# A change to a kernel

A Trainium2 kernel in Tile. Each change is traced through the code before it is run; then its result is given, and at the end why.

## The inputs

From the reference program:

~~~python
D_MODEL = 1024
BATCH = 1
SEQ = 256
DEPTH = 1
GRID_W = 64
CTX_LEN = 256
EPS = 1e-6
GLA_HEADS = 4
GLA_DK = 64
GLA_DV = 128
GLA_RANK = 16
GLA_TAU = 16.0
GLA_CHUNK = 64
GLA_QK_W = GLA_HEADS * GLA_DK
GLA_V_W = GLA_HEADS * GLA_DV
MLA_HEADS = 8
MLA_Q_RANK = 256
MLA_KV_RANK = 128
MLA_NOPE = 64
MLA_ROPE = 32
MLA_V = 64
MLA_QK = MLA_NOPE + MLA_ROPE
MLA_SCALE = MLA_QK ** -0.5
ROPE_BASE = 10000.0
Q_BLOCK = 128
N_EXPERTS = 32
TOP_K = 4
D_FF = 1024
SWIGLU_LIMIT = 7.0
SWIGLU_ALPHA = 1.702
IN_SPLITS = (GLA_QK_W, GLA_QK_W, GLA_V_W, GLA_V_W, GLA_RANK, GLA_RANK,
             MLA_Q_RANK, MLA_KV_RANK, MLA_ROPE, D_MODEL, D_MODEL)
D_IN = sum(IN_SPLITS)
kernel_name = "hybrid_gla_mla_moe_diffusion_block"
~~~

The reference program's inputs, by name, type and shape:

~~~text
x: float32 [1, 256, 1024]
c: float32 [1, 1024]
ctx: float32 [1, 256, 1024]
c_ctx: float32 [1024]
w_mod: float32 [1, 1024, 6144]
b_mod: float32 [1, 6144]
g_pre_mix: float32 [1, 1024]
g_post_mix: float32 [1, 1024]
g_pre_ffn: float32 [1, 1024]
g_post_ffn: float32 [1, 1024]
w_in: float32 [1, 1024, 4032]
gla_w_a2_f: float32 [1, 16, 256]
gla_b_a_f: float32 [1, 256]
gla_w_a2_b: float32 [1, 16, 256]
gla_b_a_b: float32 [1, 256]
gla_g_norm: float32 [1, 128]
mla_g_q: float32 [1, 256]
mla_w_uq: float32 [1, 256, 768]
mla_g_kv: float32 [1, 128]
mla_w_uk: float32 [1, 128, 512]
mla_w_uv: float32 [1, 128, 512]
w_br_gla: float32 [1, 512, 1024]
w_br_mla: float32 [1, 512, 1024]
w_out: float32 [1, 1024, 1024]
router_w: float32 [1, 1024, 32]
router_b: float32 [1, 32]
w_gate: float32 [1, 32, 1024, 1024]
b_gate: float32 [1, 32, 1024]
w_up: float32 [1, 32, 1024, 1024]
b_up: float32 [1, 32, 1024]
w_down: float32 [1, 32, 1024, 1024]
b_down: float32 [1, 32, 1024]
~~~

## The kernel

This version passes the check below. Parts that the changes do not touch are left out, as marked.

~~~python
from contextlib import ExitStack
import concourse.bass as bass
import concourse.tile as tile
from concourse import mybir
from concourse.bass import ds, ts
from concourse._compat import with_exitstack
F32 = mybir.dt.float32
F32R = mybir.dt.float32r
BF16 = mybir.dt.bfloat16
I32 = mybir.dt.int32
U32 = mybir.dt.uint32
AF = mybir.ActivationFunctionType
ALU = mybir.AluOpType
PSUM = bass.MemoryType.PSUM
D = 1024
EPS = 1e-6
NE = 32
SLOTS = 64
MORE = 32
EB = 2
LIMIT = 7.0
# ... lines 22 to 28 stand in the diff
_PC = [("gpre", 8), ("bsh", 8), ("bsc", 8), ("gpref", 8), ("bshf", 8), ("bscf", 8), ("gq", 2), ("gkv", 1),
       ("gnorm", 1)]
def _cols(table):
    at, n = {}, 0
    for name, w in table:
        at[name] = (n, w)
        n += w
    return at, n
CST, CST_N = _cols(_CST)
TAB, TAB_N = _cols(_TAB)
PC, PC_N = _cols(_PC)
class Ring:
    def __init__(self, nc, sources, follow=None):
        self.nc, self.sources, self.follow = nc, sources, follow
        self.pools, self.slots = [], 0
        self.loaded, self.issued, self.taken, self.freed = {}, 0, 0, 0
        self.order, self.last = [], None
    def add(self, pool, tag, bufs, times=1):
        self.order += [(pool, tag, bufs)] * times
        self.slots = len(self.order)
    def pump(self, most=None):
        last = min(len(self.sources), self.freed + self.slots, self.issued + (most or len(self.sources)))
        while self.issued < last:
            i = self.issued
            pool, tag, bufs = self.order[i % self.slots]
            shape, src = self.sources[i]
            t = pool.tile([128, 4096], F32, tag=tag, bufs=bufs, name=f"w{i}")
            v = t.rearrange("p (a b) -> p a b", a=shape[0])
            for part, at in src if isinstance(src, list) else [(src, slice(None))]:
                dma = self.nc.sync.dma_start(v[:, at], part)
                if self.follow and i < self.slots:
                    self.follow(dma, self.last)
                self.last = dma
            self.loaded[i] = v
            self.issued += 1
    def take(self):
        v = self.loaded.pop(self.taken)
        self.taken += 1
        return v
    def done(self, n=1):
        self.freed += n
        self.pump()
class Slots:
# ... lines 72 to 75 left out
    def pump(self, most=None):
        left = []
        waiting = set(self.busy)
        for name, tag, shape, src in self.plan:
            if tag in waiting or most == 0:
                waiting.add(tag)
                left.append((name, tag, shape, src))
                continue
            if most:
                most -= 1
            waiting.add(tag)
            self.busy.add(tag)
            t = self.pool.tile([128, 4096], F32, tag=tag, name=name)
            v = t.rearrange("p (a b) -> p a b", a=shape[0])
            for part, at in src if isinstance(src, list) else [(src, slice(None))]:
                self.last[name] = self.nc.sync.dma_start(v[at], part)
            self.views[name], self.slot[name] = v, tag
        self.plan = left
    def take(self, name):
        return self.views.pop(name)
    def done(self, name):
        self.busy.discard(self.slot[name])
        self.pump()
@with_exitstack
def block_kernel(ctx: ExitStack, tc: tile.TileContext, a, out):
    nc = tc.nc
    def pool(name, **kw):
        cm = tc.tile_pool(name=name, bufs=1, **kw)
        return cm, cm.__enter__()
    def close(cm):
        cm.__exit__(None, None, None)
# ... lines 107 to 112 stand in the diff
    wm_r = a["w_mod"].rearrange("(p j) (m n) -> p j m n", p=128, m=6)
    every = slice(None)
    def mod_src(r):
        for c in range(4):
            j = slice(2 * c, 2 * c + 2)
            if r == 0:
                yield ((8, 512), a["w_mod_a"][c])
            elif r == 1:
                yield ((2, 2048), wm[:, j, 3072:5120])
            else:
                yield ((2, 2048), [(wm_r[:, j, 2 + 3 * i], (every, every, ts(i, 1024))) for i in range(2)])
    loads = {}
    for g, r in (("a", 0), ("f", 1), ("g", 2)):
        for c, m in enumerate(mod_src(r)):
            loads[f"{g}{c}"] = m
    for i in range(8):
        loads[f"p{i}"] = ((8, 512), a["w_in"][i])
    loads["p0"] = ((8, 512), [])
    loads["b"] = ((4, 1024), [(a["b_gu"].rearrange("k p n -> p k n"), (slice(0, 96), slice(0, 2)))])
    for n in ("w_br_mla", "w_br_gla"):
# ... lines 133 to 135 left out
    plan = [tuple(x.split(":")) for x in PLAN.split()]
    ring = Slots(nc, ring_a, [(n, "wa" + t, *loads[n]) for n, t in plan])
# ... lines 138 to 143 left out
    for e in range(NE):
        for n in ("w_gate", "w_up", "w_down"):
            for c in range(2):
# ... lines 147 to 149 left out
                elif e == NE - 1 and n == "w_up":
                    shape, w = rows_of(a[n][e], c)
                    src.append((shape, [(w[:, ds(q, 1)], ds(q, 1)) for q in range(4)]))
# ... lines 153 to 155 left out
    def ahead(pool, tag, dma):
        moe.add(pool, tag, 1)
        moe.last = dma
        moe.pump(1)
# ... lines 160 to 162 left out
        o, w = PC[name]
        return pc[:, o:o + w]
    def mm(o, l, r, start, stop):
        nc.tensor.matmul(o, l, r, start=start, stop=stop)
    def mm3(o, l, r, start, stop):
        mm(o, l[0], r[0], start, False)
        mm(o, l[0], r[1], False, False)
        mm(o, l[1], r[0], False, stop)
    def rstd(dst, ss, n):
        nc.vector.tensor_scalar(dst, ss, 1.0 / n, EPS, op0=ALU.mult, op1=ALU.add)
        nc.gpsimd.tensor_tensor(dst, dst, C("nhalf")[:, :dst.shape[1]], op=ALU.pow)
    ps_cm, ps = pool("ps", space=PSUM, side="right")
    psz_cm, psz = pool("psz", space=PSUM)
    def zbank(name, shape=(128, 512)):
        return psz.tile(list(shape), F32, tag="z", bufs=4, name=name)
    def bank(name, shape=(128, 512)):
        return ps.tile(list(shape), F32, tag="b", bufs=3, name=name)
    def mbank(name, shape=(128, 512)):
# ... lines 181 to 187 stand in the diff
            return cst[:, o:o + w]
        o, w = TAB[name]
# ... lines 190 to 225 stand in the diff
    nc.vector.memset(zb, 0.0)
    nc.vector.memset(cz, 0.0)
    csig = hxp.tile([128, 8, 2], F32, name="csig")
    nc.scalar.activation(csig, cc, AF.Sigmoid)
    nc.vector.tensor_mul(cz[:, :, 0:2], cc, csig)
    one = const.tile([128, 32], F32, name="one")
    nc.vector.memset(one, 1.0)
    sums = {}
    def mod_part(name, jj, done=True):
        if not sums:
            t = ring_z.tile([128, 4096], F32, tag="wz0", name="sums")
            sums.update(f=t[:, :2048], g=t[:, 2048:])
        c, acc, first = int(name[1]), sums[name[0]], name[1] == "0" and jj == 0
        if jj == 0:
            sums[name] = ring.take(name)
        w = sums[name][:, jj]
        for n in range(2):
            v, to = w[:, ts(n, 1024)], acc[:, ts(n, 1024)]
            nc.scalar.activation(to if first else v, v, AF.Identity, scale=cz[:, 2 * c + jj, 0:1])
            if not first:
                nc.gpsimd.tensor_add(to, to, v)
        if jj == 1 and done:
            ring.done(name)
# ... lines 249 to 251 left out
    def mod_cols(pm, ms, streams, bsh, bsc, gain, mk):
# ... lines 253 to 256 left out
        for jj in range(4):
            nc.tensor.transpose(pt[:, jj], ms[:, ts(jj, 128)], C("ident"))
# ... lines 259 to 270 left out
    def split(src, p, tag, bufs=2, w=1024):
        shape = list(src.shape)
        n = 1
        for k in shape[1:]:
            n *= k
        hi, lo = (p.tile([128, w], F32R, tag=tag + t, bufs=bufs, name=tag + t)[:, :n] for t in "hl")
        if len(shape) == 3:
            hi = hi.rearrange("p (a b) -> p a b", a=shape[1])
            lo = lo.rearrange("p (a b) -> p a b", a=shape[1])
        nc.scalar.copy(hi, src)
        nc.vector.tensor_sub(lo, src, hi.bitcast(F32))
        return hi, lo
# ... lines 283 to 289 left out
    for s in range(4):
        junk = hs[s // 2][1][:, 4 * (s % 2):4 * (s % 2) + 4].rearrange("p a b -> p (a b)")
# ... lines 292 to 294 left out
    def xnT(i, j, n):
        t = gv.rearrange("p a (b c) -> p (a b) c", b=2)[:, j:] if i == 0 else \
            (zk if j >= 4 else dna.rearrange("p (a b) -> p a b", a=4))[:, j % 4:]
# ... lines 298 to 316 left out
    def pair_mods_parts(q):
        w = ring.take(f"a{q}")
# ... lines 319 to 322 left out
        ring.done(f"a{q}")
# ... lines 324 to 336 left out
    def pair_h(q):
        j = 2 * q
        for i in range(2):
            x32 = xnT(i, j, 2)
            t = h32[i] = hxp.tile([128, 2, 256], F32, tag="h32", bufs=2, name=f"h32_{i}{j}")
            A, B = (m[:, i, j:j + 2] for m in (mA, mB))
            nc.vector.tensor_scalar(t[:, 0], x32[:, 0], A[:, 0:1], B[:, 0:1], op0=ALU.mult, op1=ALU.add)
            nc.scalar.activation(t[:, 1], x32[:, 1], AF.Identity, bias=B[:, 1:2], scale=A[:, 1:2])
        for i in range(2):
            hi, lo = (v[:, j:j + 2] for v in hs[i])
            nc.scalar.copy(hi, h32[i])
            nc.vector.tensor_sub(lo, h32[i], hi.bitcast(F32))
# ... lines 349 to 353 left out
    def pair_w(q):
        hi, lo = (wsp.tile([128, 2, 512], F32R, tag="ws" + t, bufs=2, name="ws" + t) for t in "hl")
        for jj in range(2):
            nc.scalar.copy(hi[:, jj], w0[:, 2 * q + jj])
            nc.vector.tensor_sub(lo[:, jj], w0[:, 2 * q + jj], hi[:, jj].bitcast(F32))
        parts[q] = hi, lo
    def pair_z(q, which=(0, 1)):
        for jj in which:
            k = 2 * q + jj
            h = [[v[:, k] for v in hl] for hl in hs]
            wk = [v[:, jj] for v in parts[q]]
            for i in range(2):
                mm3(pza[:, i], [v[:, :128] for v in wk], h[i], k == 0 and i == 0, k == 7 and i == 1)
            for s in range(4):
                n = pd[s].shape[1]
                mm3(pd[s], [v[:, ts(s % 2, 128)] for v in h[s // 2]], [v[:, 128:128 + n] for v in wk],
                    k == 0 and s < 3, k == 7 and s != 2)
    pair_mods(0)
    warm0(8)
# ... lines 373 to 379 stand in the diff
    nc.sync.dma_start(rows.rearrange("(g r) n -> g r n", g=4)[:, 0], a["rows_b"])
    wuk = zkT.rearrange("p a b -> p (a b)")
    for t, n in ((wuk, "w_uk"), (a2, "a2")):
        nc.sync.dma_start(t, a[n])
    pair_w(0)
    pair_h(1)
    pair_z(0)
    pair_w(1)
    m = pair_mods_parts(2)
    next(m)
    pair_z(1, [0])
    next(m)
    pair_h(2)
    pair_z(1, [1])
    pair_w(2)
    nc.sync.dma_start(tab, a["tab"])
    m = pair_mods_parts(3)
    next(m)
# ... lines 398 to 403 left out
    ring.done("p0")
    close(x_cm)
    mla_cm, mla = pool("mla", side="right", reuse_waits="tile")
    wuqs = {}
    def load_uq(pr):
        wuqs[pr] = mla.tile([128, 2, 256], F32, tag="wuq", bufs=2, name=f"wuq{pr}")
        nc.scalar.dma_start(wuqs[pr], a["w_uq"][pr])
    wuv = mla.tile([128, 512], F32, tag="pe", bufs=3, name="wuv")
# ... lines 412 to 414 left out
    zr = mla.tile([128, 512], F32, tag="pe", bufs=3, name="zr")
    nc.gpsimd.memset(zr[0:64], 0.0)
    nc.vector.tensor_copy(za, pza.rearrange("p a b -> p (a b)"))
    nc.gpsimd.memset(za[32:33], 1.0)
    nc.vector.tensor_mul(zr[64:128], za[64:128], C("tabk")[64:128])
    dn = [dna[:, 384 * s:384 * s + 384] if s < 2 else dna[:, 512 + 128 * s:640 + 128 * s] for s in range(4)]
    sd = ptile("sd", [128, 8])
    rd = ptile("rd", [128, 8])
    for s in range(4):
        nc.scalar.activation(dn[s][:, :128], pd[s][:, :128], AF.Square, accum_out=sd[:, s:s + 1])
        if s < 2:
            nc.scalar.activation(dn[s][:, 128:384], pd[s][:, 128:384], AF.Square, accum_out=sd[:, 4 + s:5 + s])
# ... lines 427 to 429 left out
    for s in range(4):
        nc.vector.tensor_scalar(dn[s][:, :128], pd[s][:, :128], rd[:, s:s + 1], None, op0=ALU.mult)
        if s < 2:
            nc.vector.tensor_scalar(dn[s][:, 128:384], pd[s][:, 128:384], rd[:, 4 + s:5 + s], None, op0=ALU.mult)
    pl = [bank(f"p_la{s}") if s < 3 else mbank("p_la3") for s in range(4)]
    for i, l in enumerate((la_c, la)):
        for s in range(2):
            mm(pl[2 * i + s], za[:, ts((2 + s if i == 0 else s), 128)], a2, True, True)
            nc.scalar.activation(l[:, s], pl[2 * i + s], AF.Abs)
    p = zbank("p_kr")
    mm(p, C("rope"), zr, True, True)
    kr = dna[:, 0:512]
    pkv = zbank("p_kvT")
    for s in range(4):
        nc.tensor.transpose(pkv[:, ts(s, 128)], dn[s][:, :128], C("ident"))
    nc.vector.tensor_scalar(kvT, pkv, P("gkv"), None, op0=ALU.mult)
    pq = zbank("p_qT", (128, 2, 256))
    for k in range(2):
        for s in range(2):
            nc.tensor.transpose(pq[:, k, ts(s, 128)], dn[s][:, 128 + 128 * k:256 + 128 * k], C("ident"))
    nc.vector.tensor_copy(kr, p)
    for k in range(2):
        nc.vector.tensor_scalar(qT[:, k], pq[:, k], P("gq")[:, k:k + 1], None, op0=ALU.mult)
# ... lines 453 to 459 stand in the diff
            nc.gpsimd.tensor_copy(kts[b][i][nrs[i]], kr[nrs[i]])
    mv = gv
    tabq = C("tabq").rearrange("p (a b) -> p a b", a=2)
    qs = {}
    def uk(pr, mk=bank):
        p = mk(f"p_uk{pr}")
        mm(p, wuk[:, ts(pr, 128)], kvT, True, True)
        yield
        for i in range(2):
            r = slice(64 * i, 64 * i + 64)
            nc.vector.tensor_copy(kts[pr % 2][i][r], p[r])
        yield
    def uq(pr, mk=bank):
        w = wuqs.pop(pr)
        p = mk(f"p_uq{pr}", (128, 2, 256))
        for i in range(2):
            for k in range(2):
                mm(p[:, i], w[:, k, ts(i, 128)], qT[:, k], k == 0, k == 1)
# ... lines 478 to 480 left out
        q = qs[pr] = mla.tile([128, 2, 256], F32, tag="q", bufs=2, name=f"q{pr}")
        nc.vector.tensor_mul(q, p, tabq)
        yield
    def values(s):
        p = zbank(f"p_mv{s}")
        mm(p, kvT[:, ts(s, 128)], wuv, True, True)
# ... lines 487 to 493 left out
    for i, l in enumerate((la_c, la)):
        for s in range(2):
            nc.vector.scalar_tensor_tensor(l[:, s], pl[2 * i + s], 0.0, l[:, s], op0=ALU.min, op1=ALU.subtract)
    def cols_steps(w, c, outs):
        hi, lo = split(w[:, :, ts(c, 128)], wsp, "ws")
        yield
        for j in range(8):
            for i, o in enumerate(outs):
                mm3(o, (hi[:, j], lo[:, j]), (hs[i][0][:, j], hs[i][1][:, j]),
# ... lines 503 to 506 left out
    def tok_steps(w, c0, n, outs, j0, step, per_bank=1):
        hi, lo = split(w[:, j0:j0 + step, c0:c0 + n], wsp, "ws")
        yield
        for jj in range(step):
            if jj == step // 2:
                yield
            j = j0 + jj
            for s, (o, m) in enumerate(outs):
                h = [v[:, j, ts(s % 2, 128)] for v in hs[s // 2]]
                mm3(o, h, (hi[:, jj, :m], lo[:, jj, :m]),
                    j == 0 and s % per_bank == 0, j == 7 and s % per_bank == per_bank - 1)
    gvs = {}
    def work():
        w = ring.take("p1")
        p = zbank("p_zq", (128, 2, 256))
        for c in range(2):
            yield cols_steps(w, c, [p[:, c]]), None if c == 0 else lambda: (
                nc.vector.tensor_scalar(zq, p, 0.125, None, op0=ALU.mult))
        pk = [zbank(f"p_zk{s}") for s in range(2)]
        outs = [(pk[s // 2][:, ts(s % 2, 256)], 256) for s in range(4)]
        def keys():
            ring.done("p1")
            nc.scalar.copy(zk[:, 0:2], pk[0].rearrange("p (a b) -> p a b", a=2))
            nc.vector.tensor_copy(zk[:, 2:4], pk[1].rearrange("p (a b) -> p a b", a=2))
        for j0 in (0, 4):
            yield tok_steps(w, 256, 256, outs, j0, 4, 2), keys if j0 else None
        w2 = ring.take("p2")
        pv = [zbank(f"p_zv{s}") for s in range(4)]
        gvs.update(enumerate(pv))
# ... lines 536 to 542 stand in the diff
                    nc.vector.tensor_copy(to, p)
                    if c:
# ... lines 545 to 551 stand in the diff
    def prep():
        nonlocal ahead_
        if ahead_ is None:
            ahead_ = next(source, None)
            if ahead_:
                next(ahead_[0])
    def products():
        nonlocal now, ahead_
        if now is None:
            if ahead_ is None:
                return
            now, ahead_ = ahead_, None
        if next(now[0], now) is now:
            if now[1]:
                later.append(now[1])
            now = None
            return True
    prep()
    probs = {}
    unit = {}
    def transposed(u):
        pr, i, t = u // 4, u // 2 % 2, u % 2
        pe = unit.pop(u)
        if t == 0:
            probs[pr, i] = mla.tile([128, 4, 2, 128], F32, tag="pT", bufs=3, name=f"pT{pr}{i}")
# ... lines 577 to 597 left out
    def turned_keys():
        p = bank("p_zkT", (128, 2, 256))
        for k in range(2):
            for s in range(2):
                nc.tensor.transpose(p[:, k, ts(s, 128)], zk[:, s, ts(k, 128)], C("ident"))
        later.append(lambda: nc.vector.tensor_copy(zkT, p))
    def f_mods():
        pm = mbank("pm_f")
        mod_sum("f", pm)
        m = mod_cols(pm, hxp.tile([128, 512], F32, tag="h32", bufs=2, name="ms2"), 1, "bshf", "bscf", "gpref", bank)
# ... lines 608 to 613 left out
    for u in range(16):
        pr, i, t = u // 4, u // 2 % 2, u % 2
        p = bank(f"p_s{pr}{i}{t}")
        mm(p, qs[pr][:, i, ts(t, 128)], kts[pr % 2][i], True, True)
        mx = mla.tile([128, 4], F32, tag="mx", bufs=4, name="mx")
# ... lines 619 to 622 left out
        pe = unit[u] = mla.tile([128, 512], F32, tag="pe", bufs=3, name="pe")
        nc.scalar.activation(pe, p, AF.Exp, bias=mx[:, 0:1], accum_out=mx[:, 1:2])
# ... lines 625 to 630 left out
            products()
        if pr < 3 and u % 4 in (1, 2):
            g = (uk if u % 4 == 1 else uq)(pr + 1)
            next(g)
            later.append(lambda g=g: next(g))
        if u and u % 4 == 0:
            weighted(pr - 1)
        if u == 15:
            turned_keys()
        if u == 14:
            next(fmods)
        prep()
        for d, jj in ((0, 0), (1, 1)):
            if u - d in MODS:
                mod_part(MODS[u - d], jj)
    evac = transposed(15)
    evac()
    flush()
# ... lines 649 to 669 stand in the diff
        nc.gpsimd.memset(RB, 0.0)
        yield
        for k in range(2):
            for h in range(2):
                v, part = bias[:, k, ts(h, 512)], RB[:, k, ts(h, 512)]
                mid, low = slice(32, 64), slice(64, 96)
                nc.gpsimd.tensor_copy(part[:96], v[:96])
                yield
                nc.gpsimd.tensor_sub(part[mid], v[mid], part[mid])
                nc.gpsimd.tensor_sub(v[low], v[low], part[low])
                yield
                nc.gpsimd.tensor_copy(part[low], v[low])
                nc.gpsimd.tensor_sub(part[low], v[low], part[low])
                yield
    pool_steps = on_pool()
    def Q(n=1, mod=None, pool=0):
        for _ in range(n):
            flush()
            products()
            prep()
        if mod:
            mod_part(mod[:2], int(mod[3]), mod[:2] not in ("g2", "g3"))
        for _ in range(pool):
            next(pool_steps, None)
    st = gla.tile([128, 4, 2, 2, 128], F32, name="st")
    ke = [gla.tile([128, 2, 256], F32, tag=f"ke{s}", name=f"kec{s}") for s in range(2)]
    for s in range(2):
# ... lines 697 to 703 left out
        er = gla.tile([128, 2, 256], F32, tag="er", bufs=2, name=f"erc{s}")
        nc.scalar.activation(er, p, AF.Exp)
        nc.vector.tensor_mul(ke[s], er, zk[:, 2 + s:3 + s].to_broadcast([128, 2, 256]))
    for t in range(2):
        for c in range(2):
            nc.gpsimd.memset(kx[t][c][64 * (1 - c):64 * (1 - c) + 64], 0.0)
    Q(1, "g1:0")
    def ds_mm(p, k, s, d, first, last):
        for pr in range(2):
            for i in range(2):
                hd = 2 * pr + i
                mm(p[64 * i:64 * i + 64, d, pr], k[:, d, 64 * hd:64 * hd + 64],
                   gv[:, s, ts(hd, 128)], first is None or first and pr == 0, first is None or last and pr == 1)
# ... lines 717 to 724 left out
    def decays(t):
# ... lines 726 to 730 left out
        e1 = gla.tile([128, 2, 2, 128], F32, tag="e1", bufs=2, name=f"e1_{t}")
        e2 = gla.tile([128, 2, 2, 128], F32, tag="e2", bufs=2, name=f"e2_{t}")
# ... lines 733 to 737 left out
        er = gla.tile([128, 2, 256], F32, tag="er", bufs=2, name=f"er{t}")
        nc.scalar.activation(er, p, AF.Exp)
        for d in range(2):
            nc.vector.tensor_mul(e2[:, d], e2[:, d], zkT[:, :, ts(t, 128)])
        for c in range(2):
            r = slice(64 * c, 64 * c + 64)
            nc.vector.tensor_mul(kx[t][c][r], er[r], zk[r, t:t + 1].to_broadcast([64, 2, 256]))
        return e1, e2
    ee = [decays(0)]
    Q(1, "g1:1")
    ee.append(decays(1))
    for d in range(2):
        for i in range(2):
            nc.gpsimd.memset(qx[d][64 - 64 * i:128 - 64 * i, :, i], 0.0)
    Q(1)
    def states(i):
        ps_ = []
        for d in range(2):
            c = i if d == 0 else 3 - i
            p = bank(f"p_ds{d}{i}", (128, 2, 2, 128))
            ds_mm(p, kx[c // 2][c % 2], c // 2, d, None, None)
            ps_.append((p, c))
        for d, (p, c) in enumerate(ps_):
# ... lines 761 to 765 left out
    def queries(t):
        for d in range(2):
            for i in range(2):
                r = slice(64 * i, 64 * i + 64)
                nc.vector.tensor_mul(qx[d][r, :, i], zq[r, :, ts(t, 128)], ee[t][0][r, d])
# ... lines 771 to 773 left out
    Q(1, pool=4)
    states(2)
    flush()
    sg = dna.rearrange("p (a b) -> p a b", a=4)
    last_e = nc.scalar.activation(sg, zg, AF.Sigmoid)
    nc.vector.tensor_mul(sg, sg, zg)
    og = [ptile(n, [128, 4, 256], F32R) for n in ("ogh", "ogl")]
    pos, ats, ons, ros = {}, {}, {}, {}
    def scores(t, d):
        if d == 0:
            pos[t] = bank(f"po{t}", (128, 4, 128))
        for pr in range(2):
            p = bank(f"p_at{t}{d}{pr}", (128, 2, 128))
            mm(p, ee[t][1][:, d, pr], qx[d][:, pr].rearrange("p a b -> p (a b)"), True, True)
            at = ats[pr] = gla.tile([128, 2, 128], F32, tag="at", bufs=2, name=f"at{t}{d}{pr}")
            m = C("cumb" if d else "cumf")
            nc.vector.scalar_tensor_tensor(at, p, 16.0, m.unsqueeze(1).to_broadcast([128, 2, 128]),
                                           op0=ALU.mult, op1=ALU.mult)
    def inner(t, d):
        for pr in range(2):
            for i in range(2):
                hd = 2 * pr + i
                mm(pos[t][:, hd], ats[pr][:, i], gv[:, t, ts(hd, 128)], d == 0 and hd == 0, False)
    def outer(t):
        po = pos[t]
        for d in range(2):
            for pr in range(2):
                for i in range(2):
                    hd = 2 * pr + i
                    for c in range(2):
                        mm(po[64 * c:64 * c + 64, hd], qx[d][:, pr, i, ts(c, 64)],
                           st[:, 2 * t + c, d, pr], False, d == 1 and hd == 3)
    def norm(t):
        so = gla.tile([128, 4], F32, tag="so", bufs=2, name=f"so{t}")
        ros[t] = gla.tile([128, 4], F32, tag="ro", bufs=2, name=f"ro{t}")
        ons[t] = gla.tile([128, 4, 128], F32, tag="er", bufs=2, name=f"on{t}")
# ... lines 810 to 814 left out
    def outputs(t):
# ... lines 816 to 818 left out
        o32 = gla.tile([128, 4, 128], F32, tag="er", bufs=2, name=f"o32{t}")
# ... lines 820 to 825 left out
    Q(1, pool=2)
    inner(0, 0)
    scores(0, 1)
    Q(1, pool=1)
# ... lines 830 to 832 left out
    Q(1)
    norm(0)
    scores(1, 0)
    Q(1, pool=3)
    normed_o(0)
    inner(1, 0)
    scores(1, 1)
    Q(1, pool=3)
    outputs(0)
    inner(1, 1)
    outer(1)
    Q(1)
    norm(1)
    Q(1, "g2:0")
    normed_o(1)
    Q(1, "g2:1")
    outputs(1)
    close(gla_cm)
    nc.vector.tensor_scalar(ltb, C("revbc"), 16.0, None, op0=ALU.mult)
    nc.vector.memset(oneb, 1.0)
# ... lines 853 to 858 stand in the diff
        mm(p, fB[:, 0, j:j + 1].to_broadcast([128, 128]), rw[:, j], j == 0, j == 7)
    Q(1)
    nc.vector.tensor_add(rb, rb, p)
    nc.vector.tensor_mul(rw, rw, fA[:, 0].unsqueeze(2).to_broadcast([128, 8, 32]))
    rows_g = hxp.tile([128, 512], F32, tag="h32", bufs=2, name="rows_g")
    nc.gpsimd.memset(rows_g, 0.0)
    nc.sync.dma_start(rows_g.rearrange("(g r) n -> g r n", g=4)[:, 0], a["rows_g"])
    Q(3)
    for jj in range(2):
        mod_part("g3", jj, False)
# ... lines 869 to 878 stand in the diff
    close(hx_cm)
    def row_all(dst, k, mk):
        for n in range(2):
            p = mk("p_row")
            g = 32 * (2 * k + n)
            mm(p, C("ident")[:, g:g + 1].to_broadcast([128, 128]), rows, True, True)
            nc.scalar.copy(dst[:, ts(n, 512)], p)
    late = ctx.enter_context(tc.tile_pool(name="late", bufs=1, side="right", reuse_waits="tile"))
    op_cm, opl = pool("outp", side="right", reuse_waits="tile")
    bd = late.tile([128, D], F32, name="bd")
    nc.sync.dma_start(bd[:32], a["b_down"])
    x1 = late.tile([128, 2, D], F32, name="x1")
    for t in range(2):
        nc.sync.dma_start(x1[:, t], a["x"][ts(t, 128)])
    gta = opl.tile([128, D], F32, name="gta")
    meh = opl.tile([128, 8, 256], F32R, name="meh")
    mel = opl.tile([128, 8, 256], F32R, name="mel")
    for b, o, name in ((1, om, "w_br_mla"), (0, og, "w_br_gla")):
        w = ring.take(name)
        for c in range(4):
            hi, lo = split(w[:, :, ts(c, 256)], wsp, "ws")
            p = zbank(f"p_br{c}{b}", (128, 2, 256))
            for i in range(2):
                for k in range(4):
# ... lines 903 to 917 stand in the diff
    posm = late.tile([128, 2, 32], F32, name="posm")
    mx = late.tile([128, 2, 8], F32, name="mx")
    ix = late.tile([128, 2, 8], U32, name="ix")
    ixf = late.tile([128, 2, 4], F32, name="ixf")
    iota = C("iota")
    sx = late.tile([128, 8], F32, name="sx")
    rx = late.tile([128, 8], F32, name="rx")
    r2 = [late.tile([128, 1], F32, name=f"r2_{t}") for t in range(2)]
    zero = late.tile([128, 1], BF16, name="zero")
    nc.vector.memset(zero, 0.0)
    eq = [late.tile([128, 32, 4], F32, name=f"eq{t}") for t in range(2)]
    sm = [late.tile([128, 8], F32, name=f"sm{t}") for t in range(2)]
    def softmax(t, step):
        v = sm[t]
        if step == 0:
            nc.vector.tensor_scalar(v[:, 4:5], mx[:, t, 0:1], -1.0, None, op0=ALU.mult)
            nc.scalar.activation(v[:, 0:4], mx[:, t, 0:4], AF.Exp, bias=v[:, 4:5], accum_out=v[:, 5:6])
        else:
# ... lines 936 to 939 left out
    wo = [ring.take("wo0"), ring.take("wo1")]
# ... lines 941 to 944 left out
    def part(k):
        if k not in parts:
            src = wo[k // 4][:, k % 4]
            if k in (4, 5):
                hi, lo = (pre.tile([128, 1024], F32R, tag=("om", "og")[k - 4] + n, name=f"wo{k}{n}") for n in "hl")
                nc.scalar.copy(hi, src)
                nc.vector.tensor_sub(lo, src, hi.bitcast(F32))
                parts[k] = hi, lo
            else:
                parts[k] = split(src, wsp, "ws")
        return parts[k]
    def out_mm(k, t, n):
        hi, lo = part(k)
        mm3(pos[t][n], (meh[:, k, ts(t, 128)], mel[:, k, ts(t, 128)]), (hi[:, ts(n, 512)], lo[:, ts(n, 512)]),
            k == 0, k == 7)
    def rstd2(dst, h):
        nc.vector.tensor_scalar(dst, h[:, 0:1], h[:, 1:2], EPS, op0=ALU.add, op1=ALU.add)
        nc.gpsimd.tensor_tensor(dst, dst, C("nhalf")[:, :1], op=ALU.pow)
# ... lines 963 to 983 left out
        (nc.vector.tensor_copy if t else nc.scalar.copy)(hT[:, 4:], ps_[1])
    def square(t, g):
        nc.scalar.activation(vs[t][:, ts(g, 512)], x1[:, t, ts(g, 512)], AF.Square, scale=D ** -0.5,
                             accum_out=sx[:, 4 + 2 * t + g:5 + 2 * t + g])
    def logits(t):
        p = bank(f"p_lg{t}")[:, :32]
        for j in range(8):
            mm(p, hTs[t][:, j], rw[:, j], j == 0, j == 7)
        return p
    lgs = [late.tile([128, 32], F32, name=f"lg{t}") for t in range(2)]
    def best(t, p):
        lg = lgs[t]
        nc.vector.scalar_tensor_tensor(lg, p, r2[t], rb, op0=ALU.mult, op1=ALU.add)
        nc.vector.max(mx[:, t], lg)
        nc.vector.max_index(ix[:, t], mx[:, t], lg)
        nc.vector.tensor_scalar(ixf[:, t], ix[:, t, :4], 1.0, None, op0=ALU.add)
    def choose(t):
        nc.vector.tensor_tensor(eq[t], iota[:, :32].unsqueeze(2).to_broadcast([128, 32, 4]),
                                ixf[:, t].unsqueeze(1).to_broadcast([128, 32, 4]), op=ALU.is_equal)
        with nc.allow_low_precision(reason="0 or 1"):
            nc.vector.tensor_reduce(maskb[:, t], eq[t], axis=mybir.AxisListType.X, op=ALU.add)
    for k in (0, 1, 4, 2, 3, 5, 6, 7):
        part(k)
    pw = mbank("p_warm")
    def warm(n):
        for _ in range(n):
            mm(pw, zero.to_broadcast([128, 128]), zero.to_broadcast([128, 512]), True, True)
    for k in range(4):
        for t in range(2):
            for n in range(2):
                out_mm(k, t, n)
    for n in range(2):
        for k in range(4, 8):
            out_mm(k, 0, n)
        normed(0, n)
    residual(0)
    for k in range(4, 8):
        out_mm(k, 1, 0)
    normed(1, 0)
    turned(0)
    square(0, 0)
    for k in range(4, 8):
        out_mm(k, 1, 1)
# ... lines 1027 to 1043 left out
    close(psz_cm)
    pa_cm, psa = pool("ps_acc", space=PSUM, reuse_waits="tile")
    acc = [[psa.tile([128, 512], F32, tag=f"acc{t}{n}", name=f"acc{t}{n}") for n in range(2)] for t in range(2)]
    for t in range(2):
        for n in range(2):
            mm(acc[t][n], zero.to_broadcast([128, 128]), zero.to_broadcast([128, 512]), True, False)
    warm(4)
    p = bank("p_pos", (128, 3, 32))
    mm(p[:, 0], ltb, maskb[:, 0], True, True)
    mm(p[:, 1], ltb, maskb[:, 1], True, False)
    mm(p[:, 1], oneb, maskb[:, 0], False, True)
    mm(p[:, 2], oneb, maskb[:, 0], True, False)
    mm(p[:, 2], oneb, maskb[:, 1], False, True)
    nc.vector.scalar_tensor_tensor(posm, p[:, 0:2], 1.0, maskb, op0=ALU.add, op1=ALU.mult)
    count = late.tile([1, 32], F32, name="count")
    trips = late.tile([1, 32], I32, name="trips")
    nc.scalar.copy(count, p[0:1, 2])
    close(ps_cm)
    pb_cm, psb = pool("ps_moe", space=PSUM, side="right", reuse_waits="tile")
# ... lines 1063 to 1073 stand in the diff
        moe.add(rings[t[0]], "w" + t, 1)
    ring = moe
    ring.pump()
    loaded = ring.last
    def select(G, i, e):
        for t in range(2):
            nc.vector.tensor_scalar(G[:, t, i], iota[:, :SLOTS], posm[:, t, e:e + 1], r2[t], op0=ALU.is_equal, op1=ALU.mult)
    def gather(X, G, i, ne):
        c = slice(SLOTS * i, SLOTS * (i + ne))
        for g in range(2):
            p = bankb("p_xg", (128, 4, SLOTS * ne))
            for k in range(4):
                for t in range(2):
                    mm(p[:, k], x1[:, t, ts(4 * g + k, 128)], G[:, t, i:i + ne].rearrange("p a b -> p (a b)"), t == 0, t == 1)
            for k in range(4):
                j = 4 * g + k
                if k % 2:
                    nc.scalar.activation(X[:, j, c], p[:, k], AF.Identity, bias=fB[:, 0, j:j + 1], scale=fA[:, 0, j:j + 1])
                else:
                    nc.vector.tensor_scalar(X[:, j, c], p[:, k], fA[:, 0, j:j + 1], fB[:, 0, j:j + 1],
                                            op0=ALU.mult, op1=ALU.add)
    def gather_one(X, G, i):
# ... lines 1096 to 1104 left out
        for n in range(2):
# ... lines 1106 to 1108 left out
            for b in range(2):
                for h in range(2):
                    j = 4 * h + 2 * n + b
                    to, src = X[:, j, ds(SLOTS * i, SLOTS)], p[:, b, ts(h, SLOTS)]
                    if b:
                        nc.scalar.activation(to, src, AF.Identity, bias=fB[:, 0, j:j + 1], scale=fA[:, 0, j:j + 1])
# ... lines 1115 to 1117 left out
    def weights(es):
        n = SLOTS + MORE
        W = mo.tile([128, 2, EB, n], F32, tag="W", name="W")
        for t in range(2):
            for i, e in enumerate(es):
# ... lines 1123 to 1134 left out
    def prepare(es):
        G, X = block_tiles()
        for i, e in enumerate(es):
# ... lines 1138 to 1140 left out
    def more_gather(e, at, tag="1"):
        rep = 128 // MORE
        G = mo.tile([128, 2, MORE], F32, tag="G" + tag, name="G")
        for t in range(2):
            nc.vector.tensor_scalar(G[:, t], iota[:, at:at + MORE], posm[:, t, e:e + 1], r2[t], op0=ALU.is_equal, op1=ALU.mult)
# ... lines 1146 to 1162 left out
    def more_weights(e, at):
        W = mo.tile([128, 2, MORE], F32, tag="W2", name="W")
        for t in range(2):
            nc.vector.tensor_scalar(W[:, t], iota[:, at:at + MORE], posm[:, t, e:e + 1], comb[:, t, e:e + 1],
# ... lines 1167 to 1173 left out
    def project(k, p, e, X, o, W, slots, steps=None):
# ... lines 1175 to 1179 left out
        for c in range(2):
            for jj in range(4):
                if steps and 4 * c + jj in (3, 6):
                    steps.append(next(steps[0]))
                for h in range(ng):
                    mm(p[slots * h:slots * h + slots], X[:, 4 * c + jj, ds(o, slots)],
                       W[2 * k + c][:, jj, ts(h, width)], False, c == 1 and jj == 3)
    def gated(pg, g):
        s = mo.tile([128, 512], F32, tag="s", name="s")[:, :g.shape[1]]
# ... lines 1189 to 1225 left out
    def down(aT, W, slots, y, at=0, half=None, c=None):
# ... lines 1227 to 1238 left out
        for h in range(ng):
            to, src = y[at:at + slots, ds((c or 0) * 512 + w * h, w)], p[h][slots * h:slots * h + slots]
# ... lines 1241 to 1265 left out
    ctx.enter_context(tc.manual_schedule(engines={E.PE}))
    for e in range(NE):
# ... lines 1268 to 1270 left out
        W = [ring.take() for _ in range(6)]
        def blocks(ins=None):
            with ExitStack() as es:
                if ins is not None:
                    es.enter_context(tc.issue_after(ins))
                return nc.values_load(trips[:1, e:e + 1], min_val=0, max_val=(256 - SLOTS) // MORE)
        ahead, early = e < 1, e < 4
        rv = blocks(None if e else loaded.ins)
        pe = posm[:, :, e:e + 1]
        def more_first():
            X1 = steps[-1] if ahead else list(more_gather(e, SLOTS))[-1]
# ... lines 1282 to 1296 left out
        g = main_gate(e, X, SLOTS * i, W, steps if ahead else None)
        if early:
# ... lines 1299 to 1301 left out
            ring.done(2)
            rv = blocks(ring.last.ins)
# ... lines 1304 to 1312 left out
        ring.done(2 if early else 4)
# ... lines 1314 to 1359 left out
        ring.done(2)
# ... lines 1361 to 1389 left out
    close(pb_cm)
    close(pa_cm)
# ... lines 1392 to 1445 left out
def _layout(i):
# ... lines 1447 to 1449 left out
    d = {"x": g["x"][0], "ctx": g["ctx"][0], "w_mod": g["w_mod"][0]}
    m = d["w_mod"].reshape(128, 8, 6, 4, 256)
    d["w_mod_a"] = np.stack([m[:, :, :2, q].reshape(128, 8, 512) for q in range(4)])
    d["cst"], d["tab"] = _constants()
# ... lines 1454 to 1467 left out
    a2 = np.zeros((128, 512), f)
    a2[0:16, :256] = g["gla_w_a2_f"][0]
    a2[16:32, 256:] = g["gla_w_a2_b"][0]
    a2[32, :256] = g["gla_b_a_f"][0]
    a2[32, 256:] = g["gla_b_a_b"][0]
    d["a2"] = a2
# ... lines 1474 to 1480 left out
    for n in ("w_br_gla", "w_br_mla", "w_out", "w_gate", "w_up", "w_down", "b_down"):
# ... lines 1482 to 1486 left out
def kernel(**inputs):
# ... lines 1488 to 1491 left out
    a = {n: nc.dram_tensor(f"in_{n}_dram", v.shape, mybir.dt.from_np(v.dtype), kind="ExternalInput").ap()
# ... lines 1493 to 1498 left out
~~~

## The check

Each version is built for the chip and then run in the instruction-level simulator with its race detector on. The run must end, and the outputs must be finite and agree with the reference within bounds. A version can fail by a data race, a semaphore race, a deadlock, NaN or inf, wrong values, a read of memory that it has not written, or a refusal by the build. The simulator fills memory that was never written with NaN and refuses most reads of bytes that still belong to an earlier tile. Tile gives a tile its slot at its first write; tiles of one tag take their slots in the order in which the code first writes them, while other ready work may be reordered; a deadlock over slots is found when the kernel is built.

## Change 1, to the kernel above

~~~diff
--- before.py
+++ after.py
@@ -22,7 +22,7 @@
 ALPHA = 1.702
 PLAN = ("a0:0 p0:1 a1:2 a2:0 a3:2 f0:0 p1:1 f1:2 p2:0 f2:2 p3:1 f3:2 g0:2 p4:0 g1:2 g2:2 p5:1 g3:2 p6:0 p7:1 "
         "wo1:2 w_br_mla:0 w_br_gla:1 wo0:0")
-RING_E = "b0 b1 a0 e0 a1 a2 d0 d1 c0"
+RING_E = "a1 e0 a0 a2 c0 d0"
 _CST = [("ident", 128), ("iota", 96), ("sel", 32), ("sel2", 2), ("nhalf", 8), ("bounds", 6)]
 _TAB = [("rope", 128), ("cumf", 128), ("cumb", 128), ("revf", 128), ("revb", 128),
         ("revfc", 128), ("revbc", 128), ("ones", 128), ("tabq", 512), ("tabk", 512)]
@@ -107,6 +107,7 @@
     const = ctx.enter_context(tc.tile_pool(name="const", bufs=1))
     ring_z = ctx.enter_context(tc.tile_pool(name="ring_z", bufs=1))
     ring_a = ctx.enter_context(tc.tile_pool(name="ring_a", bufs=1))
+    ring_b = ctx.enter_context(tc.tile_pool(name="ring_b", bufs=1))
     def rows_of(w, c):
         return ((4, 1024), w.rearrange("(k p) n -> p k n", p=128)[:, 4 * c:4 * c + 4])
     wm = a["w_mod"].rearrange("(p j) n -> p j n", p=128)
@@ -181,7 +182,6 @@
         return ps.tile(list(shape), F32, tag="m", bufs=1, name=name)
     ws_cm, wsp = pool("ws")
     pre_cm, pre = pool("pre")
-    tab = pre.tile([128, TAB_N], F32, name="tab")
     def C(name):
         if name in CST:
             o, w = CST[name]
@@ -190,36 +190,42 @@
         return tab[:, o:o + w]
     def ptile(name, shape, dt=F32):
         return pre.tile(shape, dt, tag=name, name=name)
-    za = ptile("za", [128, 512])
-    kvT = ptile("kvT", [128, 512])
-    qT = ptile("qT", [128, 2, 256])
-    zq = ptile("zq", [128, 2, 256])
-    zk = ptile("zk", [128, 4, 256])
-    zkT = ptile("zkT", [128, 2, 256])
-    gv = ptile("gv", [128, 4, 512])
-    dna = ptile("dn", [128, 1024])
+    places = [ring_b.tile([128, 4096], F32, tag=f"wb{k}", name=f"place{k}") for k in range(3)]
+    def place(k, at, n, *shape):
+        t = places[k][:, at:at + n]
+        return t.rearrange("p (a b) -> p a b", a=shape[0]) if shape else t
+    tab = place(0, 0, TAB_N)
+    za = place(0, 2048, 512)
+    kvT = place(0, 2560, 512)
+    qT = place(0, 3072, 512, 2)
+    zq = place(0, 3584, 512, 2)
+    zk = place(1, 0, 1024, 4)
+    gv = place(1, 1024, 2048, 4)
+    dna = place(1, 3072, 1024)
+    zg = place(2, 0, 1024, 4)
+    a2 = place(2, 0, 512)
+    zkT = place(2, 1024, 512, 2)
     om = [ptile(n, [128, 4, 256], F32R) for n in ("omh", "oml")]
     la_c, la = (pre.tile([128, 2, 512], F32, tag=n, name="la" + n) for n in ("ogh", "ogl"))
-    a2 = pre.tile([128, 512], F32, tag="zg", name="a2")
     hx_cm, hxp = pool("hx", side="right")
-    hc_cm, hcp = pool("hc")
     x_cm, xp = pool("xp", side="right")
-    hs = [(p.tile([128, 8, 256], F32R, name="hh"), p.tile([128, 8, 256], F32R, name="hl")) for p in (hxp, hcp)]
+    hs = [[p.tile([128, 8, 256], F32R, tag=f"h{i}" + t, name=f"h{i}" + t) for t in "hl"] for i, p in enumerate((hxp, pre))]
     cc = hxp.tile([128, 8, 2], F32, name="cc")
     xt = [xp.tile([128, D], F32, tag=f"x{s}", name=f"x{s}") for s in range(4)]
     nc.scalar.dma_start(cc, a["cc"])
     E = mybir.EngineType
     begin = tc.manual_schedule(engines={E.PE, E.DVE, E.Activation, E.Pool, E.SP})
     begin.__enter__()
+    ring.pump(2)
     for s in range(4):
         nc.sync.dma_start(xt[s], a["x" if s < 2 else "ctx"][128 * (s % 2):128 * (s % 2) + 128])
     nc.scalar.dma_start(cst, a["cst"])
     nc.scalar.dma_start(pc, a["pc"])
-    ring.pump()
     w0 = ring.take("p0")
     def load_p0(k):
         nc.sync.dma_start(w0[:, ts(k, 2)], a["w_in"][0][:, ts(k, 2)])
     load_p0(0)
+    ring.pump()
     load_p0(1)
     cz = hxp.tile([128, 8, 32], F32, name="cz")
     zb = xp.tile([128, 512], BF16, name="zb")
@@ -373,7 +379,6 @@
     pair_h(0)
     pair_mods(1)
     warm0(2)
-    load_p0(2)
     load_p0(3)
     nc.sync.dma_start(rw, a["router_w"])
     nc.sync.dma_start(rb, a["router_b"])
@@ -453,7 +458,7 @@
     for f, b, c in ((AF.Exp, 0.0, -1.0), (AF.Ln, 1.0, 1.0)):
         for l in (la_c, la):
             nc.scalar.activation(l, l, f, bias=b, scale=c)
-    kts = [[mla.tile([128, 512], F32, tag=f"k{b}{i}", name=f"k{b}{i}") for i in range(2)] for b in range(2)]
+    kts = [[place(2, 1536 + 1024 * b + 512 * i, 512) for i in range(2)] for b in range(2)]
     nrs = [slice(64 - 64 * i, 128 - 64 * i) for i in range(2)]
     for b in range(2):
         for i in range(2):
@@ -536,7 +541,7 @@
         for j0 in range(0, 8, 2):
             yield tok_steps(w2, 0, 512, [(pv[s], 512) for s in range(4)], j0, 2), (lambda: ring.done("p2")) if j0 == 6 else None
         for n in range(5):
-            w, dst = ring.take(f"p{3 + n}"), zm[:, 4 * n - 4:4 * n] if n else zg
+            w, dst = ring.take(f"p{3 + n}"), zm[(n - 1) // 2][:, 4 * n - 4 - 8 * ((n - 1) // 2):][:, :4] if n else zg
             for c in range(0, 4, 2):
                 p = zbank("p_gate", (128, 2, 256))
                 def gate(n=n, p=p, to=dst[:, c:c + 2], c=c):
@@ -545,7 +550,6 @@
                         ring.done(f"p{3 + n}")
                 for i in range(2):
                     yield cols_steps(w, c + i, [p[:, i]]), gate if i else None
-    zg = ptile("zg", [128, 4, 256])
     later = []
     source = work()
     now, ahead_ = None, None
@@ -649,21 +653,19 @@
     next(fmods)
     weighted(3)
     flush()
-    gv = ptile("gv", [128, 4, 512])
     for s in range(4):
         (nc.vector.tensor_copy if s % 2 else nc.scalar.copy)(gv[:, s], gvs[s])
     close(mla_cm)
-    close(hc_cm)
-    zm_cm, zmp = pool("zm", reuse_waits="tile")
-    zm = zmp.tile([128, 16, 256], F32, name="zm")
+    zm = [pre.tile([128, 8, 256], F32, tag="h1" + t, name="zm" + t) for t in "hl"]
     gla_cm, gla = pool("gla", reuse_waits="tile")
     ltb = const.tile([128, 128], BF16, name="ltb")
     oneb = const.tile([128, 128], BF16, name="oneb")
     RB = const.tile([128, 2, D], BF16, name="RB")
     sel = const.tile([128, 32], BF16, name="selb")
-    kx = [[gla.tile([128, 2, 256], F32, tag=f"kx{t}{c}", name=f"kx{t}{c}") for c in range(2)] for t in range(2)]
-    qx = [gla.tile([128, 2, 2, 128], F32, tag=f"qx{d}", name=f"qx{d}") for d in range(2)]
-    bias = zm[:, 8:16].rearrange("p a b -> p (a b)").rearrange("p (a b) -> p a b", a=2)
+    kx = [[place(2, 1536 + 1024 * t + 512 * c, 512, 2) for c in range(2)] for t in range(2)]
+    qx = [t.rearrange("p (a b c) -> p a b c", a=2, b=2) for t in
+          (place(2, 3584, 512), gla.tile([128, 512], F32, tag="qx1", name="qx1"))]
+    bias = zm[1].rearrange("p a b -> p (a b)").rearrange("p (a b) -> p a b", a=2)
     bias_dma = nc.sync.dma_start(bias[:96], a["b_gu"].rearrange("k p n -> p k n"))
     side = []
     def on_pool():
@@ -853,6 +855,7 @@
     nc.vector.tensor_copy(sel, C("sel"))
     Q(1)
     ring.done("g2")
+    ahead(ring_b, "wb0", None)
     fA, fB = mods
     p = zbank("p_rc")[:, :32]
     for j in range(8):
@@ -869,10 +872,10 @@
     while now or ahead_:
         Q(1)
     flush()
+    ahead(ring_b, "wb1", None)
     ring.done("g3")
     pm_g = mbank("pm_g")
     mod_sum("g", pm_g)
-    ahead(ring_z, "wz0", None)
     nc.vector.tensor_add(rows, pm_g, rows)
     nc.vector.tensor_mul(rows, rows, rows_g)
     begin.__exit__(None, None, None)
@@ -903,15 +906,18 @@
                     mm3(p[:, i], (hi[:, k, ts(i, 128)], lo[:, k, ts(i, 128)]),
                         [v[:, k] for v in o],
                         k == 0, k == 3)
-            v = zm[:, 8 * b + 2 * c:8 * b + 2 * c + 2]
+            v = zm[b][:, 2 * c:2 * c + 2]
             with tc.issue_after(last_e.ins):
                 nc.scalar.activation(v, v, AF.Sigmoid)
             nc.vector.tensor_mul(v, v, p)
             if b == 0:
-                nc.vector.tensor_add(v, v, zm[:, 8 + 2 * c:10 + 2 * c])
+                nc.vector.tensor_add(v, v, zm[1][:, 2 * c:2 * c + 2])
                 nc.scalar.copy(meh[:, 2 * c:2 * c + 2], v)
                 nc.vector.tensor_sub(mel[:, 2 * c:2 * c + 2], v, meh[:, 2 * c:2 * c + 2].bitcast(F32))
         ring.done(name)
+        if b:
+            ahead(ring_b, "wb2", None)
+            ahead(ring_z, "wz0", None)
     row_all(gta, 0, mbank)
     comb = late.tile([128, 2, 32], F32, name="comb")
     maskb = late.tile([128, 2, 32], BF16, name="maskb")
@@ -1063,11 +1069,10 @@
     def bankb(name, shape=(128, 512), tag="b"):
         return psb.tile(list(shape), F32, tag=tag, bufs=2, name=name)
     close(op_cm)
-    close(zm_cm)
     close(pre_cm)
     close(ws_cm)
     rings = {"a": ring_a}
-    for n in "cbde":
+    for n in "cde":
         rings[n] = ctx.enter_context(tc.tile_pool(name="ring_" + n, bufs=1, reuse_waits="tile"))
     mo = ctx.enter_context(tc.tile_pool(name="moe", bufs=1, side="right", reuse_waits="tile"))
     for t in RING_E.split():
~~~

### Trace

1. The diff, hunk by hunk.
- `RING_E`: nine entries become six; `b0 b1 d1` leave the late list.
- New pool `ring_b` (bufs=1), open for the whole kernel.
- `tab` leaves pool `pre`.
- Three tiles `places` of [128, 4096] F32, tags `wb0..wb2`; `tab, za, kvT, qT, zq, zk, gv, dna, zg, a2, zkT` become column views. Pool `hc` goes; `hs[1]` moves to `pre`, tags `h1h/h1l`. `ring.pump(2)` is added before the x loads; `ring.pump()` moves behind `load_p0(0)`.
- `load_p0(2)` is removed; `load_p0(3)` stays.
- `kts` become views of place 2, columns 1536 to 3584.
- The `p4..p7` destination indexes the two-part `zm`.
- The tile `zg` is no longer made here.
- The second `gv` tile goes; `zm` becomes two tiles on tags `h1h/h1l`; `kx`, `qx[0]` go to place 2; `bias` becomes `zm[1]`.
- `ahead(ring_b, "wb0")`, then `"wb1"`; `ahead(ring_z, "wz0")` moves later.
- `zm[b]` indexing in the branch merge; `ahead` for `wb2` and `wz0` when b is 1.
- `close(zm_cm)` goes; late ring pools are `cde`.

2. Who writes `w0`? The plan entry is `loads["p0"] = ((8, 512), [])`, an empty list of sources. `Slots.pump` makes the tile, tag `wa1`, views it as [128, 8, 512], and its loop `for part, at in src if isinstance(src, list)` runs zero times. So only `load_p0` fills it: `nc.sync.dma_start(w0[:, ts(k, 2)], a["w_in"][0][:, ts(k, 2)])`.
- k=0 writes rows 0,1 (columns 0 to 1023 of the tile).
- k=1 writes rows 2,3.
- k=2 wrote rows 4,5 (columns 2048 to 3071, bytes 8192 to 12287 per partition).
- k=3 writes rows 6,7.
After the change the calls are `load_p0(0)`, `load_p0(1)`, `load_p0(3)`. The diff adds no other call with k=2.

3. Who reads rows 4,5? `pair_w(q)` does `nc.scalar.copy(hi[:, jj], w0[:, 2 * q + jj])` and `nc.vector.tensor_sub(lo[:, jj], w0[:, 2 * q + jj], ...)`.
- q=0 reads rows 0,1: written by k=0.
- q=1 reads rows 2,3: written by k=1.
- q=2 reads rows 4,5: no writer.
- q=3 would read rows 6,7: written by k=3.
`pair_w(2)` is printed, unchanged, right after `pair_z(1, [1])`. Can a later line fill the rows in time? Lines 398 to 403 are left out, but they come after `pair_w(2)` in the code and are untouched by the diff. Did an earlier tile use this slot? `PLAN` begins `a0:0 p0:1 a1:2`, so p0 is the first tile of tag `wa1`, and no earlier write reaches those bytes. The ScalarE copy with jj=0 therefore reads row 4 of `w0`, all 128 partitions, never written, on every schedule. If the read went on, the NaN fill would pass through `hi`/`lo` into `mm3` for k=4,5, hence into `pza` and all `pd[s]`.

4. Does `ring.pump(2)` reach p0 before `ring.take("p0")`? Trip one: a0, tag `wa0`, most 2 to 1. Trip two: p0, tag `wa1`, most 1 to 0. Trip three onward: `most == 0` holds, entries go to `left`. `views["p0"]` exists at the take. The later `ring.pump()` finds `wa0`, `wa1` busy and issues a1 on `wa2`. This closes, and it also confirms that neither pump writes into `w0`.

5. Layout of the places. `TAB_N` = 8 × 128 + 2 × 512 = 2048, so `tab` ends where `za` starts at 2048; `kvT` 2560, `qT` 3072, `zq` 3584 to 4096. Place 1: `zk` 0 to 1024, `gv` 1024 to 3072, `dna` 3072 to 4096. Place 2: `zg` 0 to 1024, `zkT` 1024 to 1536, `kts` at 1536, 2048, 2560, 3072, ending at 3584, `qx[0]` 3584 to 4096. All lie inside 4096 columns.

6. Shared bytes inside place 2. `a2` (0 to 512) lies under `zg`. `a2` is read by `mm(pl[2 * i + s], za[...], a2, True, True)`; `zg` is written by the gate copy for p3, later in the code, in the same tile, so Tile holds that write behind the read. `kx` covers `kts`: its memsets come after the last score matmul `kts[pr % 2][i]` at u=15. `kx` is filled by a memset on one half and `tensor_mul` on the other. `qx[0]` and `qx[1]` likewise get `memset(qx[d][64 - 64 * i:128 - 64 * i, :, i], 0.0)` plus `queries`. Each view has its writer before its reader.

7. `gv` is now one view. `mv = gv` holds the MLA values until `weighted(3)`; the copies `gv[:, s]` from `gvs[s]` follow `weighted(3)` and `flush()` in the code. The write-after-read lies within one tile and is tracked.

8. The `zm` index. n=1: `zm[0][:, 0:][:, :4]`, rows 0 to 3. n=2: `zm[0]` rows 4 to 7. n=3: 12 − 4 − 8 = 0, `zm[1]` rows 0 to 3. n=4: `zm[1]` rows 4 to 7. This matches old rows 0 to 15, and `zm[b][:, 2 * c:2 * c + 2]` matches `8 * b + 2 * c`. `bias` in `zm[1]` is the old rows 8 to 15.

9. Tags `h1h/h1l` have one slot each. `zm` takes them after `hs[1]` is released. Is `hs[1]` read after the first `zm` write? It is read by `cols_steps` only for i=1, and by `tok_steps` for s ≥ 2. The gate steps pass `[p[:, i]]`, one output, so only `hs[0]`. The last user of `hs[1]` is the p2 step j0=6, whose results `gvs` are copied out before `zm` is declared. The sizes agree, 8192 bytes each. No cycle over slots appears.

10. The expert ring. `ahead` adds `wb0, wb1, wb2, wz0`, then six late entries: ten slots, as before (one plus nine). Each new `wb` tile waits for its place's release. Place 0 is last read by `C("revbc")` before the `wb0` call, unless a left-out line reads `tab` later; lines 869 to 878 and those around are only partly printed. Place 2's last readers, `sg` from `zg` and the GLA steps, precede its call. Place 1 holds `sg` in `dna`, used in `outputs`, before `wb1`. `row_all` uses `C("ident")`, which is in `cst`. The load is issued on the SP queue ahead of the `rows_g` load, which only delays it.

11. Space. `ring_b` adds 48 KiB; about 46 KiB of tiles move into it from `pre`, `mla` and `gla`, `zm` drops its 16 KiB pool, while `hs[1]` moves to `pre`. Late: ring pools go from b2+c1+d2+e1 to c1+d1+e1 plus three `wb`, six slots either way. The total cannot be formed from the printed lines.

12. Weighing. The relayout holds on the printed lines; a space refusal or slot cycle at build is possible but has no support. The missing `load_p0(2)` is certain on every schedule and is met early, at `pair_w(2)`, where ScalarE reads unwritten rows 4,5 of `w0`. NaN in the outputs would be its consequence if the read itself went unreported. The forecast is a failure at that read of never-written memory.

Verdict before the run: it reads memory that it has not written, or goes out of bounds (chance of passing: 2 in 100).

### Result

The version read memory that it had not written, or went out of bounds.

~~~text
RuntimeError: Attempt to read data for sbuf tensor p0_108 (id: 25) accessed memory that's uninitialized
~~~

## Trying a fix

Steps 2 and 3 of the trace found this fault. The tensor `p0_108` in the message is the tile behind `w0`: its plan entry has no sources, and with `load_p0(2)` removed, rows 4 and 5 have no writer before `pair_w(2)` reads them. The repair restores that load.

~~~diff
--- before.py
+++ after.py
@@ -380,4 +380,5 @@
     pair_mods(1)
     warm0(2)
+    load_p0(2)
     load_p0(3)
     nc.sync.dma_start(rw, a["router_w"])
~~~

With `load_p0(2)` back, the four calls write rows 0 to 7 of `w0`, each ahead of its `pair_w`, and Tile makes the reads wait for the loads. The tile and its slot do not change, so no space is added. The build already passed with the new layout, since the message comes from the run. A later fault in the shared places or in the ring order could still have been hidden, but the trace found none. Chance of passing: 92 in 100.

The patched version passed the check.

The pass confirms that the restored load gives rows 4 and 5 their data, and that the new layout builds and agrees with the reference within the check's bounds; the patched version was not run on a chip. The patch cures the fault and gives up only the removal of that one load. The places, the two-part `zm` and the new ring stay. The printed code shows no other place to mend.

## Why change 1 failed

Every row whose data is used needs an earlier write, in the same tile, of the data it should hold. The rule comes from the check, and from the code, where an empty source list leaves the tile to `load_p0`. Before the change the dropped call alone protected these rows.

A chip would be harmed too (not run): leftover SBUF bytes would stand in for the weights of k=4 and k=5 in `pair_z` and enter `pza` and every `pd[s]`.

The trace in hindsight. Steps 2 and 3 decided it, and their rows and bytes recount correctly.

Step 8 stands on recount: with n=4, (n − 1) // 2 = 1 and 16 − 4 − 8 = 4 gives `zm[1]` rows 4 to 7, and n=1 to 3 hold as well. Two side remarks are false, and neither bears on the fault. Step 10 calls lines 869 to 878 only partly printed, but the diff prints all ten. Step 11 counts about 46 KiB of tiles moving from `pre`, `mla` and `gla`; 46 KiB is the share of `pre` (38) and `mla` (8) alone, and `kx` and `qx[0]` from `gla` add 10 KiB, of which the 8 KiB of `kx` reuse the columns of `kts`.

The first run reached the simulator, which settles the doubts of steps 9 to 11 on space and slot cycles at build. The patched version then ran to the end with the relayout in place, so no second fault that the check can see lay behind the first. Steps 10 and 11 named parts of the code that are not printed as a limit on what they could say; step 3 named left-out lines too, but those come after `pair_w(2)`.

To carry over. When a tile is filled piece by piece through separate calls such as `load_p0(k)` and a change edits those calls, list the rows each remaining call writes and match them against every row the consumers read.
